# A change to a kernel

A Trainium2 kernel in Tile. Each change is traced through the code before it is run; then its result is given, and at the end why.

## The inputs

From the reference program:

~~~python
D_MODEL = 1024
BATCH = 1
SEQ = 256
DEPTH = 2
HEAD_DIM = 64
NSA_HEADS = 8
NSA_GROUPS = 2
CMP_BLOCK = 32
CMP_STRIDE = 16
CMP_HIDDEN = 256
SEL_BLOCK = 64
SEL_TOPK = 8
NSA_WINDOW = 512
SWA_HEADS = 8
SWA_GROUPS = 2
SWA_WINDOW = 128
FOX_HEADS = 8
FOX_GATE_BIAS = 3.0
Q_BLOCK = 128
REL_BUCKETS = 32
REL_MAX_DIST = 128
D_FF = 2816
N_BRANCH = 3
LN_EPS = 1e-5
DN_ALPHA = (2 * DEPTH) ** 0.25
DN_BETA = (8 * DEPTH) ** -0.25
W_A = NSA_HEADS * HEAD_DIM
KV_A = NSA_GROUPS * HEAD_DIM
W_B = SWA_HEADS * HEAD_DIM
KV_B = SWA_GROUPS * HEAD_DIM
W_C = FOX_HEADS * HEAD_DIM
D_IN = W_A + 6 * KV_A + 3 * NSA_HEADS + W_B + 2 * KV_B + 3 * W_C + FOX_HEADS
N_MIXERS = 2
SSD_D_INNER = 2 * D_MODEL
SSD_HEAD_DIM = 64
SSD_N_HEADS = SSD_D_INNER // SSD_HEAD_DIM
SSD_N_GROUPS = 4
SSD_HEADS_PER_GROUP = SSD_N_HEADS // SSD_N_GROUPS
SSD_D_STATE = 128
SSD_D_CONV = 4
SSD_CHUNK = 128
SSD_CONV_DIM = SSD_D_INNER + 2 * SSD_N_GROUPS * SSD_D_STATE
ATT_HEAD_DIM = 64
ROPE_THETA = 500000.0
def setup_inputs(seed=0):
    out = dict(first_inputs(seed))
    for name, value in second_inputs(seed + 1).items():
        if name != "x":
            out[name + "_2"] = value
    return out
def setup_inputs(seed=0):
    import zlib
    import numpy as np
    out = dict(_drawn_inputs(seed))
    spreads = {}
    factors = {'cmp_pe_k': 28.302,
     'cmp_pe_v': 5.167,
     'swa_sinks': 7.675,
     'fox_b_f': 39.64,
     'b_gate': 51.826,
     'ssd_conv_b_2': 3.151,
     'ssd_d_2': 30.103,
     'ssd_norm_w_2': 5.033,
     'moe_b_router_group_2': 18.366,
     'moe_b_router_expert_2': 6.492}
    for name, (base, spread) in spreads.items():
        noise = np.random.default_rng([zlib.crc32(name.encode()), seed]).standard_normal(out[name].shape)
        drawn = base * np.exp(spread * noise) if base else spread * noise
        out[name] = jnp.asarray(drawn.astype(out[name].dtype))
    for name, factor in factors.items():
        out[name] = (out[name] * factor).astype(out[name].dtype)
    return out
~~~

## The kernel

This version passes the check below. Parts that the changes do not touch are left out, as marked.

~~~python
import math
from contextlib import ExitStack, contextmanager
import numpy as np
import concourse.bass as bass
import concourse.tile as tile
from concourse import mybir
from concourse._compat import with_exitstack
F32 = mybir.dt.float32
F32R = mybir.dt.float32r
I32 = mybir.dt.int32
AF = mybir.ActivationFunctionType
ALU = mybir.AluOpType
AX = mybir.AxisListType
PSUM = bass.MemoryType.PSUM
D = 1024
S = 256
KC = D // 128
# ... lines 18 to 22 left out
ALPHA = float((2 * DEPTH) ** 0.25)
# ... lines 24 to 31 left out
def tile_stack(ctx: ExitStack, tc: tile.TileContext, a: dict, out: bass.AP, stop=None, start=None, phases=None):
    nc = tc.nc
    def pool(name, bufs, space=bass.MemoryType.SB, side=None):
        return tc.tile_pool(name=name, bufs=bufs, space=space, side=side, reuse_waits="tile")
    const = ctx.enter_context(pool(name="const", bufs=1))
    wraw = ctx.enter_context(pool(name="wraw", bufs=5))
    xp = ctx.enter_context(pool(name="xp", bufs=1))
    def raw_tile(shape, name="w"):
        return wraw.tile(shape, F32, tag="w", name=name)
# ... lines 41 to 46 left out
    def split(w, shape):
# ... lines 48 to 51 left out
        nc.vector.tensor_tensor(out=lo, in0=w, in1=hi.bitcast(F32), op=ALU.subtract)
# ... lines 53 to 57 left out
    def load_cols(src, c0, n=256):
        t = raw_tile([128, KC, n])
        nc.sync.dma_start(out=t, in_=src[:, c0:c0 + n].rearrange("(c p) m -> p c m", p=128))
        return t
    def load_rows(src, r0, n=2):
        t = raw_tile([128, n, D])
        nc.sync.dma_start(out=t, in_=src[r0 * 128:(r0 + n) * 128, :].rearrange("(c p) m -> p c m", p=128))
        return t
    def mm3(o, wh, wl, xh, xl, first, last, skip=False):
        nc.tensor.matmul(out=o, lhsT=wh, rhs=xh, start=first, stop=False, skip_group_check=skip)
        nc.tensor.matmul(out=o, lhsT=wh, rhs=xl, start=False, stop=False, skip_group_check=skip)
        nc.tensor.matmul(out=o, lhsT=wl, rhs=xh, start=False, stop=last, skip_group_check=skip)
# ... lines 70 to 87 left out
    def load_params(pp, pq):
# ... lines 89 to 92 left out
        base = 0
# ... lines 94 to 98 left out
        for name, ap, n in rows:
            pcol[name] = base
            done = 0
            while done < n:
                ti, r = divmod(base + done, 128)
# ... lines 104 to 106 left out
            base += n
# ... lines 108 to 116 left out
    X = {}
    def x_tile(key, shape=(128, KC, S), dtype=F32R):
        return xp.tile(list(shape), dtype, tag="x" + key, name="x" + key)
    def new_x():
        X["h"], X["l"] = x_tile("h"), x_tile("l")
    def split_x(c):
        nc.scalar.activation(out=X["h"][:, c, :], in_=xT[:, c, :], func=AF.Copy)
        nc.vector.tensor_tensor(out=X["l"][:, c, :], in0=xT[:, c, :], in1=X["h"][:, c, :].bitcast(F32), op=ALU.subtract)
    def table(name):
        tc.keep_in_program_order(nc.scalar.preload_act_table_set(name))
    def last_chunks(accs, ks, first):
        def f(c):
            cs = slice(c * 128, (c + 1) * 128)
            for n, (wh, wl, mh, ml) in enumerate(ks):
# ... lines 131 to 133 left out
    def finish(accs, last, scale, g, b, write=None):
        with pool(name="lnps", bufs=1, space=PSUM) as lps, pool(name="lnr", bufs=1, side="right") as lr, \
# ... lines 136 to 140 left out
            for c in range(KC):
# ... lines 142 to 147 left out
                nc.vector.tensor_tensor(out=rT[:, c, :], in0=rT[:, c, :], in1=st[:, 0, :], op=ALU.subtract)
# ... lines 149 to 156 left out
            nc.vector.scalar_tensor_tensor(out=v, in0=sv, scalar=eps_t[scale], in1=nw, op0=ALU.add, op1=ALU.subtract)
# ... lines 158 to 163 left out
            for c in range(KC):
                nc.vector.tensor_tensor(out=rT[:, c, :], in0=rT[:, c, :], in1=st[:, 1, :], op=ALU.subtract)
            if write is None:
                new_x()
            for c in range(KC):
# ... lines 169 to 174 left out
                nc.scalar.activation(out=X["h"][:, c, :], in_=y, func=AF.Identity, bias=b(c), scale=1.0)
                nc.vector.scalar_tensor_tensor(out=X["l"][:, c, :], in0=y, scalar=b(c), in1=X["h"][:, c, :].bitcast(F32),
                                               op0=ALU.add, op1=ALU.subtract)
# ... lines 178 to 183 left out
    def ffn(l, w1, w2, g, b, setup=None):
        with split_pool(6), pool(name="accps", bufs=1, space=PSUM) as aps, \
# ... lines 186 to 191 left out
            def down(j):
                wd = raw["d", j // 2]
                return split(wd[:, j % 2, :], [128, D]) + hs.pop(j)
# ... lines 195 to 200 left out
            def gate_up(js):
                gus = [gps.tile([128, 2, S], F32, tag="gu", name="gu") for _ in js]
                ws = [(gus[k], i, split(raw[key, j // 2][:, :, (j % 2) * 128:(j % 2 + 1) * 128], [128, KC, 128]))
                      for k, j in enumerate(js) for i, key in enumerate(("g", "u"))]
                for part in ((ws,) if len(js) > 1 else (ws[:1], ws[1:])):
                    for c in range(KC):
                        for gu, i, (wh, wl) in part:
                            mm3(gu[:, i, :], wh[:, c, :], wl[:, c, :], X["h"][:, c, :], X["l"][:, c, :],
                                first=(c == 0 and (i == 0 or len(js) == 1)), last=(c == KC - 1), skip=True)
                for gu, j in zip(gus, js):
# ... lines 211 to 218 left out
                    nc.vector.tensor_tensor(out=h_lo, in0=h, in1=h_hi.bitcast(F32), op=ALU.subtract)
# ... lines 220 to 249 left out
    def log_sigmoid(pool, x, shape):
        q = log1p_exp_neg_abs(pool, x, shape, "ls")
        r = pool.tile(shape, F32, tag="lsr", name="lsr")
        nc.vector.scalar_tensor_tensor(out=r, in0=x, scalar=0.0, in1=q, op0=ALU.min, op1=ALU.subtract)
# ... lines 254 to 264 left out
    def bias_tile(pool, h):
        t = pool.tile([128, S], F32, tag="bias", name="bias", bufs=3)
        src = btab[0:1, 0:1]
        nc.scalar.dma_start(out=t, in_=bass.AP(tensor=src.tensor, offset=src.offset + h * TW + 127, ap=[[16 * TW - 1, 128], [1, S]]))
        return t
    def setup_mix(pp, pq):
# ... lines 271 to 273 left out
        nc.scalar.dma_start(out=nsink, in_=a["swa_sinks"].rearrange("l h -> (l h)").unsqueeze(0).to_broadcast([128, DEPTH * 8]))
        nc.vector.tensor_scalar(out=nsink, in0=nsink, scalar1=-1.0, scalar2=None, op0=ALU.mult)
        nc.vector.memset(fbias, 0.0)
        for l in range(DEPTH):
            nc.scalar.dma_start(out=fbias[24:32, l:l + 1], in_=a["fox_b_f"][l].unsqueeze(1))
            for i, n in enumerate(("cmp_pe_k", "cmp_pe_v")):
# ... lines 280 to 295 left out
        nc.scalar.dma_start(out=btab, in_=frow.rearrange("h j -> (h j)").unsqueeze(0).to_broadcast([128, 16 * TW]))
# ... lines 297 to 301 left out
    def token_mix(l):
        w_in, w_gate, w_out = a["w_in"][l], a["w_gate"][l], a["w_out"][l]
        with split_pool(SPLITS), ExitStack() as st:
# ... lines 305 to 313 left out
            def load(src, c0, n=256):
                t = raw_tile([128, KC, n])
                nc.sync.dma_start(out=t, in_=src[:, c0:c0 + n].rearrange("(c p) m -> p c m", p=128))
                return t
            def proj(wh, wl, m=128):
                ps = pps.tile([128, S], F32, tag="pp", name="pp")
                for c in range(KC):
                    mm3(ps[0:m], wh[:, c], wl[:, c], X["h"][:, c, :], X["l"][:, c, :], first=(c == 0), last=(c == KC - 1))
                return ps
            def proj_cols(t, c0, n=128):
                wh, wl = split(t[:, :, c0:c0 + n], [128, KC, n])
                return proj(wh, wl, n)
            def split_pair(t0, t1, c0):
                hi = hl["p"].tile([128, KC, 2, 64], F32R, tag="wh", name="wh")
                lo = hl["p"].tile([128, KC, 2, 64], F32R, tag="wl", name="wl")
                for g, (t, c) in enumerate(((t0, c0[0]), (t1, c0[1]))):
                    w = t[:, :, c:c + 64]
                    nc.scalar.activation(out=hi[:, :, g, :], in_=w, func=AF.Copy)
                    nc.vector.tensor_tensor(out=lo[:, :, g, :], in0=w, in1=hi[:, :, g, :].bitcast(F32), op=ALU.subtract)
# ... lines 333 to 359 left out
            def blocks(t, c0, i):
                b = ap_.tile([128, 16, 30], F32, name=f"blk{i}")
                for g in range(2):
                    hi, lo = split_pair(t, t, (c0 + g * 64, c0 + g * 64))
                    ps = proj(hi.rearrange("p c g d -> p c (g d)"), lo.rearrange("p c g d -> p c (g d)"))
                    for hf in range(2):
                        pr = slice(hf * 64, hf * 64 + 64)
                        nc.vector.tensor_tensor(
                            out=b[pr, :, g * 15:(g + 1) * 15].rearrange("p i n -> p n i"),
                            in0=ps[pr, hf * 16:hf * 16 + 240].rearrange("p (n i) -> p n i", i=16),
                            in1=pe[pr, l, i, :].unsqueeze(1).to_broadcast([64, 15, 16]), op=ALU.add)
# ... lines 371 to 397 left out
            def compress(i, nm):
                hps = scp.tile([30, 256], F32, tag="sc", name="hid")
                w1 = a[f"cmp_{nm}_w1"][l].rearrange("(h i d) m -> h d i m", h=2, d=64)
                for q in range(2):
                    t = raw_tile([128, 8, 256])
                    for hf in range(2):
                        nc.sync.dma_start(out=t[hf * 64:hf * 64 + 64], in_=w1[hf][:, q * 8:(q + 1) * 8, :])
# ... lines 405 to 416 left out
                hT = wk.tile([128, 2, 2, 4, 32], F32, tag="hidT", name="hidT", bufs=1)
                nc.gpsimd.memset(hT, 0.0)
                for c in range(2):
                    nc.vector.tensor_copy(out=hT[:, c, :, :, 0:15],
                                          in_=pt[:, c, :].rearrange("p (g n) -> p g n", g=2).unsqueeze(2).to_broadcast([128, 2, 4, 15]))
                w2 = wk.tile([128, 2, 64], F32, tag="cw2", name="cw2", bufs=1)
                nc.sync.dma_start(out=w2, in_=a[f"cmp_{nm}_w2"][l].rearrange("(c p) m -> p c m", p=128))
                return hT, w2
            hT, w2 = compress(0, "k")
# ... lines 426 to 428 left out
            for g in range(2):
                for c in range(2):
                    nc.tensor.matmul(out=ps[g * 64:g * 64 + 64], lhsT=w2[:, c, :], rhs=hT[:, c, g, 0, 0:15], start=(c == 0), stop=(c == 1))
# ... lines 432 to 434 left out
            hT, w2 = compress(1, "v")
# ... lines 436 to 438 left out
            for g in range(2):
                for c in range(2):
                    nc.tensor.matmul(out=ps[:, g, :], lhsT=hT[:, c, g].rearrange("p j n -> p (j n)"), rhs=w2[:, c, :],
# ... lines 442 to 446 left out
            for g in range(2):
# ... lines 448 to 457 left out
                nc.vector.reduce_max(out=m, in_=sv.rearrange("p i j n -> p (i j) n"), axis=AX.X)
                mb = m.rearrange("p (i j) -> p i j", i=2).unsqueeze(3).to_broadcast([128, 2, 4, 15])
                nc.vector.tensor_tensor(out=sv, in0=sv, in1=mb, op=ALU.subtract)
                nc.scalar.activation(out=sv, in_=sv, func=AF.Exp)
                nc.vector.tensor_tensor(out=sv, in0=sv, in1=cmask.unsqueeze(2).to_broadcast([128, 2, 4, 15]), op=ALU.mult)
                r = wk.tile([128, 8], F32, tag="cr", name="cr")
                nc.vector.reduce_sum(out=r, in_=sv.rearrange("p i j n -> p (i j) n"), axis=AX.X)
# ... lines 465 to 468 left out
                nc.vector.tensor_tensor(out=sv, in0=sv, in1=rv.unsqueeze(3).to_broadcast([128, 2, 4, 15]), op=ALU.mult)
# ... lines 470 to 473 left out
            def attend(q, kz, bias, sink=None, gate=None, extra=None):
# ... lines 475 to 482 left out
                for i, (sl, b) in enumerate(((slice(0, 128), bias[:, 128:256]), (slice(128, 384), bias))):
# ... lines 484 to 486 left out
                if sink is not None:
                    es = wk.tile([128, 2], F32, tag="es", name="es", bufs=3)
                    nc.vector.tensor_scalar(out=es, in0=m[:, 0:2], scalar1=sink, scalar2=None, op0=ALU.subtract)
# ... lines 490 to 502 left out
            def pv(po, jobs):
                n = len(jobs[0])
                for i in range(n):
                    for part in range(2):
                        for g in range(2):
                            v0, v1, pT = jobs[g][i]
                            o = po[g * 64:g * 64 + 64]
                            if part == 0:
                                nc.tensor.matmul(out=o, lhsT=v0, rhs=pT[:, 0:S], start=(i == 0), stop=(i == n - 1 and v1 is None), skip_group_check=True)
                            elif v1 is not None:
                                nc.tensor.matmul(out=o[:, 128:256], lhsT=v1, rhs=pT[:, S:384], start=False, stop=(i == n - 1), skip_group_check=True)
            def out_pair(po, oh, ol, j):
                nc.scalar.activation(out=oh[:, j, :], in_=po, func=AF.Copy)
                nc.vector.tensor_tensor(out=ol[:, j, :], in0=po, in1=oh[:, j, :].bitcast(F32), op=ALU.subtract)
# ... lines 517 to 519 left out
            def branch_gate(r):
                gt = ap_.tile([128, KC, S], F32, tag="gt", name="gt", bufs=2)
                for q in range(4):
                    t = load(w_gate, r * D + q * 256)
                    for i in range(2):
                        c = q * 2 + i
                        ps = proj_cols(t, i * 128)
                        nc.scalar.activation(out=gt[:, c, :], in_=ps, func=AF.Tanh, bias=bg[:, l, r * KC + c:r * KC + c + 1], scale=0.5)
                return gt
            def branch_out(r, w, pair, oh, ol, gt, done=None):
                for q in range(2):
# ... lines 531 to 537 left out
                    for i in range(2):
                        wh, wl = split(t[:, :, i * 256:(i + 1) * 256], [128, 4, 256])
                        for k in range(2):
# ... lines 541 to 545 left out
                            if r == 0:
                                nc.vector.scalar_tensor_tensor(out=mg[:, c, :], in0=gt[:, c, :], scalar=1.0, in1=ps, op0=ALU.add, op1=ALU.mult)
                            else:
                                nc.vector.scalar_tensor_tensor(out=gt[:, c, :], in0=gt[:, c, :], scalar=1.0, in1=ps, op0=ALU.add, op1=ALU.mult)
                                nc.vector.tensor_tensor(out=mg[:, c, :], in0=mg[:, c, :], in1=gt[:, c, :], op=ALU.add)
# ... lines 551 to 553 left out
            for j in range(4):
                jobs = []
                for g in range(2):
# ... lines 557 to 559 left out
                    for br, (kz, v) in enumerate(((kz_s, v_s), (kz_w, v_w))):
# ... lines 561 to 566 left out
            gt = branch_gate(0)
            branch_out(0, a["w_br_a"][l], True, oh, ol, gt)
# ... lines 569 to 585 left out
            gt = branch_gate(1)
            branch_out(1, a["w_br_b"][l], True, oh, ol, gt)
# ... lines 588 to 602 left out
            nc.tensor.matmul(out=ps, lhsT=lf[:, 0, :], rhs=tri, start=True, stop=False, skip_group_check=True)
            nc.tensor.matmul(out=ps[:, 128:256], lhsT=lf[:, 1, :], rhs=tri[:, 0:128], start=False, stop=True, skip_group_check=True)
            nc.vector.tensor_scalar(out=ncum[0:8], in0=ps, scalar1=-1.0, scalar2=None, op0=ALU.mult)
            oh, ol = o_tiles()
            for j in range(4):
                jobs = []
                for g in range(2):
                    h = j * 2 + g
                    pT = attend(q_c[:, j, :], kz_c[:, h, :], causal, extra=(ident[:, h:h + 1].to_broadcast([128, 128]), ncum))
# ... lines 612 to 615 left out
            gt = branch_gate(2)
# ... lines 617 to 625 left out
            def done(c):
# ... lines 627 to 629 left out
                nc.vector.tensor_tensor(out=ml, in0=mg[:, c, :], in1=mh.bitcast(F32), op=ALU.subtract)
# ... lines 631 to 633 left out
            branch_out(2, a["w_br_c"][l], False, oh, ol, gt, done)
# ... lines 635 to 645 left out
    def setup_ssd():
        d = a["ssd_d_2"][0].rearrange("(j t) -> t j", t=2)
        for t in range(2):
            nc.scalar.dma_start(out=dcol[t * 64:t * 64 + 64], in_=d[t].unsqueeze(0).to_broadcast([64, 16]))
        nc.vector.tensor_scalar(out=dcol, in0=dcol, scalar1=0.5, scalar2=None, op0=ALU.mult)
        nc.scalar.dma_start(out=arow, in_=a["ssd_a_log_2"].to_broadcast([128, HS]))
# ... lines 652 to 655 left out
    def project(pp, t, c0, n=128):
        wh, wl = split(t[:, :, c0:c0 + n], [128, KC, n])
        ps = pp.tile([128, S], F32, tag="pp", name="pp")
        for c in range(KC):
            mm3(ps[0:n], wh[:, c], wl[:, c], X["h"][:, c, :], X["l"][:, c, :], first=(c == 0), last=(c == KC - 1))
# ... lines 661 to 670 left out
    def ssd(g, b):
        w_in, w_out = a["ssd_w_in_2"][0], a["ssd_w_out_2"][0]
        with split_pool(SPLITS), ExitStack() as st:
# ... lines 674 to 680 left out
            yps = st2.enter_context(pool(name="yps", bufs=2, space=PSUM))
# ... lines 682 to 695 left out
            nc.vector.tensor_tensor(out=da, in0=dt, in1=arow.unsqueeze(1).to_broadcast([128, 2, HS]), op=ALU.mult)
# ... lines 697 to 707 left out
            nc.tensor.matmul(out=ps, lhsT=da[:, 0, :], rhs=tri, start=True, stop=False, skip_group_check=True)
            nc.tensor.matmul(out=ps[:, 128:256], lhsT=da[:, 1, :], rhs=tri[:, 0:128], start=False, stop=True, skip_group_check=True)
            nc.vector.tensor_copy(out=csT[0:HS], in_=ps)
            def conv(ps, c, dst):
# ... lines 712 to 718 left out
                nc.vector.scalar_tensor_tensor(out=dst, in0=e, scalar=1.0, in1=acc, op0=ALU.add, op1=ALU.mult)
# ... lines 720 to 735 left out
            def mix(j):
# ... lines 737 to 740 left out
                nc.vector.tensor_tensor(out=xr, in0=pt.rearrange("p i (h d) -> p i h d", h=2),
                                        in1=dth[:, :, 2 * j:2 * j + 2].unsqueeze(3).to_broadcast([128, 2, 2, 64]), op=ALU.mult)
                ms = []
                for k in range(2):
                    h = 2 * j + k
                    ps = bcp.tile([128, S], F32, tag="bc", name="bc")
                    nc.tensor.matmul(out=ps, lhsT=ident[:, h:h + 1].to_broadcast([128, 128]), rhs=csT, start=True, stop=True)
                    e = wk.tile([128, 384], F32, tag="e", name="e", bufs=3)
                    nc.vector.tensor_scalar(out=e[:, 0:256], in0=ps, scalar1=cs[:, 0, h:h + 1], scalar2=0.0, op0=ALU.subtract, op1=ALU.min)
                    nc.vector.tensor_scalar(out=e[:, 256:384], in0=ps[:, 128:256], scalar1=cs[:, 1, h:h + 1], scalar2=0.0,
                                            op0=ALU.subtract, op1=ALU.min)
# ... lines 752 to 754 left out
                yp = yps.tile([128, S], F32, tag="y", name="yp")
                for part in range(2):
                    for k in range(2):
                        o = yp[k * 64:k * 64 + 64]
                        if part == 0:
                            nc.tensor.matmul(out=o, lhsT=xr[:, 0, k, :], rhs=ms[k][:, 0:256], start=True, stop=False, skip_group_check=True)
                        else:
                            nc.tensor.matmul(out=o[:, 128:256], lhsT=xr[:, 1, k, :], rhs=ms[k][:, 256:384], start=False, stop=True,
                                             skip_group_check=True)
                nc.vector.scalar_tensor_tensor(out=y[:, j, :], in0=xs[:, j, :], scalar=dcol[:, j:j + 1], in1=yp, op0=ALU.mult, op1=ALU.add)
# ... lines 765 to 783 left out
            for k in range(GS):
# ... lines 785 to 792 left out
                for j in range(4 * k, 4 * k + 4):
# ... lines 794 to 798 left out
                    nc.vector.tensor_tensor(out=yl, in0=y[:, j, :], in1=yh.bitcast(F32), op=ALU.subtract)
# ... lines 800 to 807 left out
    def dilated(g_, b_):
        wq, wo = a["attn_w_qkv_2"][0], a["attn_w_o_2"][0]
        with split_pool(SPLITS), ExitStack() as st:
# ... lines 811 to 825 left out
            nc.scalar.dma_start(out=pi, in_=a["positions_2"].to_broadcast([128, S]))
# ... lines 827 to 831 left out
            nc.vector.tensor_scalar(out=kk, in0=kk, scalar1=12582912.0, scalar2=None, op0=ALU.subtract)
# ... lines 833 to 837 left out
            nc.vector.tensor_scalar(out=kk, in0=cosf, scalar1=math.pi, scalar2=-2.0 * math.pi, op0=ALU.is_gt, op1=ALU.mult)
# ... lines 839 to 847 left out
            def load128(c0):
                t = raw_tile([128, KC, 128])
                nc.sync.dma_start(out=t, in_=wq[:, c0:c0 + 128].rearrange("(c p) m -> p c m", p=128))
                return t
            def rope(ps, scale, dst=None, kz=None):
# ... lines 853 to 859 left out
                if dst is not None:
                    nc.vector.tensor_tensor(out=dst, in0=f, in1=t, op=ALU.add)
# ... lines 862 to 871 left out
            for j in range(4):
                qs, ks, vs = [], [], []
                for p in range(3):
                    c0 = p * 1536 + j * 128
                    q = wk.tile([128, S], F32, tag=f"q{p}", name="q")
                    rope(project(pps, load128(c0), 0), 0.125, dst=q)
                    kz = kzs[(j % 2) * 3 + p]
                    rope(project(pps, load128(c0 + 512), 0), 1.0, kz=kz)
                    ps = project(pps, load128(c0 + 1024), 0)
# ... lines 881 to 891 left out
                for k in range(2):
                    m = wk.tile([128, 16], F32, tag="m", name="m")
                    ss = []
                    for p in range(3):
# ... lines 896 to 899 left out
                        for i, (sl, bs) in enumerate(((slice(0, 128), masks[:, p, 128:256]), (slice(128, 384), masks[:, p, :]))):
                            nc.vector.tensor_tensor_reduce(out=s[:, sl], in0=sc[:, sl], in1=bs, scale=-1.0,
# ... lines 902 to 904 left out
                    for p in range(3):
                        for i, sl in enumerate((slice(0, 128), slice(128, 384))):
# ... lines 907 to 912 left out
                    for p in range(3):
                        for i, sl in enumerate((slice(0, 128), slice(128, 384))):
# ... lines 915 to 919 left out
                        nc.scalar.activation(out=pT, in_=pt, func=AF.Copy)
                        js.append(pT)
                    pts.append(js)
                po = pop.tile([128, S], F32, tag="po", name="po")
                for p in range(3):
                    for part in range(2):
                        for k in range(2):
                            o = po[k * 64:k * 64 + 64]
                            v = vs[p][:, part, k * 64:k * 64 + 64]
                            if part == 0:
                                nc.tensor.matmul(out=o, lhsT=v, rhs=pts[k][p][:, 0:256], start=(p == 0), stop=False, skip_group_check=True)
                            else:
                                nc.tensor.matmul(out=o[:, 128:256], lhsT=v, rhs=pts[k][p][:, 256:384], start=False, stop=(p == 2),
                                                 skip_group_check=True)
                nc.scalar.activation(out=oh[:, j, :], in_=po, func=AF.Copy)
                nc.vector.tensor_tensor(out=ol[:, j, :], in0=po, in1=oh[:, j, :].bitcast(F32), op=ALU.subtract)
            st2.close()
            acp = st.enter_context(pool(name="dacc", bufs=1, space=PSUM))
            accs = [acp.tile([128, 2, S], F32, name=f"dacc{i}") for i in range(4)]
            ops = []
            for j in range(4):
                if j % 2 == 0:
                    w = load_rows(wo, j)
                ops.append(split(w[:, j % 2, :], [128, D]) + (oh[:, j, :], ol[:, j, :]))
            finish(accs, last_chunks(accs, ops, True), 1.0, g_, b_)
    NE, CAP, HID, NOV = 32, 64, 512, 7
    AHEAD = 11
    MOREQ = 8
    U32 = mybir.dt.uint32
    iota = const.tile([128, 64], F32, name="iota")
    rw = const.tile([128, DEPTH, KC, 36], F32, name="rw")
    rb = const.tile([36, DEPTH], F32, name="rb")
    def setup_moe():
        nc.scalar.dma_start(out=iota, in_=a["c_iota"])
        for l in range(DEPTH):
            nc.scalar.dma_start(out=rw[:, l, :, 0:4], in_=a["moe_w_router_group_2"][l].rearrange("(c p) m -> p c m", p=128))
            nc.scalar.dma_start(out=rw[:, l, :, 4:36], in_=a["moe_w_router_expert_2"][l].rearrange("(c p) m -> p c m", p=128))
            nc.scalar.dma_start(out=rb[0:4, l:l + 1], in_=a["moe_b_router_group_2"][l].unsqueeze(1))
            nc.scalar.dma_start(out=rb[4:36, l:l + 1], in_=a["moe_b_router_expert_2"][l].unsqueeze(1))
    def moe(l, g_, b_, write=None):
        w_g, w_u, w_d = a["moe_w_gate_2"][l], a["moe_w_up_2"][l], a["moe_w_down_2"][l]
        with split_pool(1), ExitStack() as st:
            acp = st.enter_context(pool(name="eacc", bufs=1, space=PSUM))
            accs = [acp.tile([128, 2, S], F32, name=f"eacc{i}") for i in range(4)]
            st3 = st.enter_context(ExitStack())
            big = st3.enter_context(pool(name="moeb", bufs=1))
            wk = st3.enter_context(pool(name="moew", bufs=2))
            rt = st3.enter_context(pool(name="moer", bufs=1))
            mp = st3.enter_context(pool(name="em", bufs=2, space=PSUM))
            st4 = st.enter_context(ExitStack())
            ahead = [st4.enter_context(pool(name=f"ahead{i}", bufs=1)) for i in range(AHEAD)]
            gup = st4.enter_context(pool(name="egu", bufs=1, space=PSUM))
            def T(shape, name, dtype=F32):
                return rt.tile(shape, dtype, name=name)
            turn = [-1]
            wh, wl = split(rw[:, l], [128, KC, 36])
            ps = mp.tile([36, S], F32, tag="m", name="lgp")
            for c in range(KC):
                mm3(ps, wh[:, c, :], wl[:, c, :], X["h"][:, c, :], X["l"][:, c, :], first=(c == 0), last=(c == KC - 1))
            lf = T([36, S], "lf")
            nc.scalar.activation(out=lf, in_=ps, func=AF.Identity, bias=rb[:, l:l + 1], scale=1.0)
            pt = mp.tile([128, 2, 36], F32, tag="m", name="lgt")
            for i in range(2):
                nc.tensor.transpose(pt[:, i, :], lf[:, i * 128:(i + 1) * 128], ident[0:36, 0:36])
            lg = T([128, 2, 36], "lg")
            nc.vector.tensor_copy(out=lg, in_=pt)
            def top(x, name):
                v, ix, f = T([128, 2, 8], name + "v"), T([128, 2, 8], name + "i", U32), T([128, 2, 8], name + "f")
# ... lines 988 to 992 left out
            gl = T([128, 2, 8], "gl")
# ... lines 994 to 996 left out
            ge = T([128, 2, 4], "ge")
            nc.vector.tensor_tensor(out=ge, in0=lg[:, :, 0:4], in1=gv[:, :, 0:1].to_broadcast([128, 2, 4]), op=ALU.subtract)
            nc.scalar.activation(out=ge, in_=ge, func=AF.Exp)
            gw = T([128, 2], "gw")
            nc.vector.reduce_sum(out=gw, in_=ge, axis=AX.X)
            nc.vector.reciprocal(out=gw, in_=gw)
            go = T([128, 2, 4], "go")
            for i in range(2):
                nc.vector.tensor_scalar(out=go[:, i, :], in0=iota[:, 0:4], scalar1=gi[:, i, 0:1], scalar2=None, op0=ALU.is_equal)
            el = T([128, 2, 8], "el")
            lt = T([128, 2, 8, 4], "lt")
            for i in range(2):
                nc.vector.tensor_tensor(out=lt[:, i], in0=lg[:, i, 4:36].rearrange("p (g j) -> p j g", g=4),
                                        in1=go[:, i, :].unsqueeze(1).to_broadcast([128, 8, 4]), op=ALU.mult)
            nc.vector.reduce_sum(out=el.rearrange("p i j -> p (i j)"), in_=lt.rearrange("p i j g -> p (i j) g"), axis=AX.X)
            ev, ei = top(el, "e")
            w2 = T([128, 2, 2], "w2")
            nc.vector.tensor_tensor(out=w2, in0=ev[:, :, 0:2], in1=ev[:, :, 0:1].to_broadcast([128, 2, 2]), op=ALU.subtract)
            nc.scalar.activation(out=w2, in_=w2, func=AF.Exp)
            wsum = T([128, 2], "wsum")
            nc.vector.reduce_sum(out=wsum, in_=w2, axis=AX.X)
            nc.vector.reciprocal(out=wsum, in_=wsum)
            nc.vector.tensor_tensor(out=wsum, in0=wsum, in1=gw, op=ALU.mult)
            nc.vector.tensor_tensor(out=w2, in0=w2, in1=wsum.unsqueeze(2).to_broadcast([128, 2, 2]), op=ALU.mult)
            eid = T([128, 2, 2], "eid")
            for i in range(2):
                nc.vector.tensor_scalar(out=eid[:, i, :], in0=ei[:, i, 0:2], scalar1=1.0, scalar2=None, op0=ALU.mult)
                nc.vector.scalar_tensor_tensor(out=eid[:, i, :], in0=gi[:, i, 0:1].to_broadcast([128, 2]), scalar=8.0, in1=eid[:, i, :],
                                               op0=ALU.mult, op1=ALU.add)
            xt = big.tile([128, 2, D], F32, name="xtok")
            for i in range(2):
                for q in range(2):
                    pt = mp.tile([128, 4, 128], F32, tag="m", name="xtp")
                    for c in range(4):
                        nc.tensor.transpose(pt[:, c, :], xT[:, q * 4 + c, i * 128:(i + 1) * 128], ident)
                    nc.scalar.activation(out=xt[:, i, q * 512:(q + 1) * 512], in_=pt.rearrange("p c t -> p (c t)"), func=AF.Copy)
            mk = T([128, 2, NE], "mk")
            gt = T([128, 2, NE], "gt")
            for i in range(2):
                a1 = wk.tile([128, NE], F32, tag="a1", name="a1")
                nc.vector.tensor_scalar(out=mk[:, i, :], in0=iota[:, 0:NE], scalar1=eid[:, i, 0:1], scalar2=None, op0=ALU.is_equal)
                nc.vector.tensor_scalar(out=a1, in0=iota[:, 0:NE], scalar1=eid[:, i, 1:2], scalar2=None, op0=ALU.is_equal)
                nc.vector.tensor_scalar(out=gt[:, i, :], in0=mk[:, i, :], scalar1=w2[:, i, 0:1], scalar2=None, op0=ALU.mult)
                nc.vector.scalar_tensor_tensor(out=gt[:, i, :], in0=a1, scalar=w2[:, i, 1:2], in1=gt[:, i, :], op0=ALU.mult, op1=ALU.add)
                nc.vector.tensor_tensor(out=mk[:, i, :], in0=mk[:, i, :], in1=a1, op=ALU.add)
            ps = mp.tile([128, 3, NE], F32, tag="m", name="rkp")
            allones = tri[:, 128:256]
            nc.tensor.matmul(out=ps[:, 0, :], lhsT=tri[:, 0:128], rhs=mk[:, 0, :], start=True, stop=True)
            nc.tensor.matmul(out=ps[:, 1, :], lhsT=tri[:, 0:128], rhs=mk[:, 1, :], start=True, stop=False)
            nc.tensor.matmul(out=ps[:, 1, :], lhsT=allones, rhs=mk[:, 0, :], start=False, stop=True)
            nc.tensor.matmul(out=ps[:, 2, :], lhsT=allones, rhs=mk[:, 0, :], start=True, stop=False)
            nc.tensor.matmul(out=ps[:, 2, :], lhsT=allones, rhs=mk[:, 1, :], start=False, stop=True)
            rk = T([128, 2, NE], "rk")
            nc.vector.tensor_tensor(out=rk, in0=ps[:, 0:2, :], in1=mk, op=ALU.mult)
            nc.vector.tensor_scalar(out=rk, in0=rk, scalar1=-1.0, scalar2=None, op0=ALU.add)
            cnt = T([128, NE], "cnt")
            nov = T([128, NE], "nov")
            fst = T([128, NE], "fst")
            nc.vector.tensor_copy(out=cnt, in_=ps[:, 2, :])
            nc.vector.tensor_scalar(out=nov, in0=cnt, scalar1=float(CAP), scalar2=None, op0=ALU.is_gt)
            for k in (2, 3):
                nc.vector.scalar_tensor_tensor(out=nov, in0=cnt, scalar=float(k * CAP), in1=nov, op0=ALU.is_gt, op1=ALU.add)
            nc.vector.tensor_tensor_scan(out=fst, data0=allones[:, 0:NE], data1=nov, initial=0.0, op0=ALU.mult, op1=ALU.add)
            ib = T([1, 8], "ib", I32)
            fb = T([128, 8], "fb")
            nc.vector.tensor_copy(out=fb[:, 7:8], in_=fst[:, NE - 1:NE])
            nc.vector.tensor_tensor(out=fst, in0=fst, in1=nov, op=ALU.subtract)
            sel = T([128, NOV, NE], "sel")
            s2 = T([128, NOV, NE], "s2")
            bs = [128, NOV, NE]
            ibv = iota[:, 0:NOV].unsqueeze(2).to_broadcast(bs)
            nc.vector.tensor_tensor(out=s2, in0=ibv, in1=fst.unsqueeze(1).to_broadcast(bs), op=ALU.subtract)
            nc.vector.tensor_scalar(out=sel, in0=s2, scalar1=0.0, scalar2=None, op0=ALU.is_ge)
            lt2 = T([128, NOV, NE], "lt2")
            nc.vector.tensor_tensor(out=lt2, in0=s2, in1=nov.unsqueeze(1).to_broadcast(bs), op=ALU.is_lt)
            nc.vector.tensor_tensor(out=sel, in0=sel, in1=lt2, op=ALU.mult)
            nc.vector.tensor_scalar(out=s2, in0=s2, scalar1=float(CAP), scalar2=float(CAP), op0=ALU.mult, op1=ALU.add)
            nc.vector.tensor_tensor(out=s2, in0=s2, in1=sel, op=ALU.mult)
            base = T([128, NOV], "base")
            nc.vector.reduce_sum(out=base, in_=s2, axis=AX.X)
            nc.vector.tensor_tensor(out=lt2, in0=sel, in1=iota[:, 0:NE].unsqueeze(1).to_broadcast(bs), op=ALU.mult)
            nc.vector.reduce_sum(out=fb[:, 0:NOV], in_=lt2, axis=AX.X)
            nc.vector.tensor_copy(out=ib, in_=fb[0:1, :])
            rkb = T([128, 2, 8], "rkb")
            gtb = T([128, 2, 8], "gtb")
            nc.vector.memset(rkb, 0.0)
            nc.vector.memset(gtb, 0.0)
            for i in range(2):
                for src, dst in ((rk, rkb), (gt, gtb)):
                    nc.vector.tensor_tensor(out=lt2, in0=sel, in1=src[:, i, :].unsqueeze(1).to_broadcast(bs), op=ALU.mult)
                    nc.vector.reduce_sum(out=dst[:, i, 0:NOV], in_=lt2, axis=AX.X)
                nc.vector.tensor_tensor(out=rkb[:, i, 0:NOV], in0=rkb[:, i, 0:NOV], in1=base, op=ALU.subtract)
            def run(os, ogs, loads, n, first, last):
                P = n * CAP
                wg, wu, wd = loads
                xg = wk.tile([128, KC, 128], F32, tag="xg", name="xg", bufs=1)
                for q in range(2):
                    ps = mp.tile([128, 4, 128], F32, tag="m", name="xgp")
                    for c in range(4):
                        for i in range(2):
                            nc.tensor.matmul(out=ps[:, c, 0:P], lhsT=xt[:, i, (q * 4 + c) * 128:(q * 4 + c + 1) * 128], rhs=os[i],
                                             start=(i == 0), stop=(i == 1))
                    nc.vector.tensor_copy(out=xg[:, q * 4:q * 4 + 4, 0:P], in_=ps[:, :, 0:P])
                ogp = mp.tile([128, S], F32, tag="m", name="ogp")
                for i in range(2):
                    nc.tensor.transpose(ogp[0:P, i * 128:(i + 1) * 128], ogs[i], ident)
                og = wk.tile([128, S], F32, tag="og", name="og", bufs=1)
                nc.scalar.activation(out=og[0:P], in_=ogp[0:P], func=AF.Copy)
                gps = gup.tile([128, HID], F32, tag="g", name="gps")
                ups = gup.tile([128, HID], F32, tag="u", name="ups")
                for h in range(2):
                    for w, o in ((wg, gps), (wu, ups)):
                        for c in range(4):
                            for e in range(n):
                                nc.tensor.matmul(out=o[e * CAP:(e + 1) * CAP], lhsT=xg[:, h * 4 + c, e * CAP:(e + 1) * CAP],
                                                 rhs=w[e][h][:, c, :], start=(h + c == 0), stop=(h == 1 and c == 3), skip_group_check=True)
                t = wk.tile([128, HID], F32, tag="t", name="t", bufs=1)
                nc.scalar.activation(out=t[0:P], in_=gps[0:P], func=AF.Tanh, scale=0.5)
                nc.vector.scalar_tensor_tensor(out=t[0:P], in0=t[0:P], scalar=1.0, in1=gps[0:P], op0=ALU.add, op1=ALU.mult)
                nc.vector.tensor_tensor(out=t[0:P], in0=t[0:P], in1=ups[0:P], op=ALU.mult)
                ht = mp.tile([128, 4, 128], F32, tag="m", name="htp")
                for c in range(4):
                    nc.tensor.transpose(ht[:, c, 0:P], t[0:P, c * 128:(c + 1) * 128], ident[0:P, 0:P])
                hT = wk.tile([128, 4, 128], F32, tag="hT", name="hT", bufs=1)
                nc.vector.tensor_copy(out=hT[:, :, 0:P], in_=ht[:, :, 0:P])
                y = wk.tile([128, D], F32, tag="y", name="y", bufs=1)
                for hf in range(2):
                    yp = mp.tile([128, 512], F32, tag="m", name="yp")
                    for c in range(4):
                        for e in range(n):
                            nc.tensor.matmul(out=yp[e * CAP:(e + 1) * CAP], lhsT=hT[:, c, e * CAP:(e + 1) * CAP],
                                             rhs=wd[e][c // 2][:, c % 2, hf * 512:(hf + 1) * 512], start=(c == 0), stop=(c == 3),
                                             skip_group_check=True)
                    nc.scalar.activation(out=y[0:P, hf * 512:(hf + 1) * 512], in_=yp[0:P], func=AF.Copy, scale=0.5)
                def combine(c):
                    nc.tensor.matmul(out=accs[c // 2][:, c % 2, :], lhsT=y[0:P, c * 128:(c + 1) * 128], rhs=og[0:P],
                                     start=(first and c % 2 == 0), stop=last, skip_group_check=True)
                if last:
                    return combine
                for c in range(KC):
                    combine(c)
            def next_tile(shape):
                turn[0] += 1
                k = turn[0] % (AHEAD + 7)
                if k < 5:
                    return raw_tile(shape)
                if k < AHEAD + 5:
                    return ahead[k - 5].tile(shape, F32, tag="a", name="wa")
                return x_tile("hl"[k - AHEAD - 5], shape, F32)
            def load(ws):
                wg, wu, wd = [], [], []
                for e in ws:
                    wg.append([]), wu.append([]), wd.append([])
                for h in range(2):
                    for k, dst in ((0, wg), (1, wu)):
                        for e, w in enumerate(ws):
                            t = next_tile([128, 4, HID])
                            nc.sync.dma_start(out=t, in_=w[k][h * 512:(h + 1) * 512, :].rearrange("(c p) m -> p c m", p=128))
                            dst[e].append(t)
                for h in range(2):
                    for e, w in enumerate(ws):
                        t = next_tile([128, 2, D])
                        nc.sync.dma_start(out=t, in_=w[2][h * 256:(h + 1) * 256, :].rearrange("(c p) m -> p c m", p=128))
                        wd[e].append(t)
                return wg, wu, wd
            def pair(q):
                ld = load([(w_g[e], w_u[e], w_d[e]) for e in (2 * q, 2 * q + 1)])
                os, ogs = [], []
                for i in range(2):
                    o = wk.tile([128, 2, CAP], F32, tag=f"ot{i}", name="ot")
                    nc.vector.tensor_tensor(out=o, in0=iota[:, 0:CAP].unsqueeze(1).to_broadcast([128, 2, CAP]),
                                            in1=rk[:, i, 2 * q:2 * q + 2].unsqueeze(2).to_broadcast([128, 2, CAP]), op=ALU.is_equal)
                    og = wk.tile([128, 2, CAP], F32, tag=f"ogt{i}", name="ogt")
                    nc.vector.tensor_tensor(out=og, in0=o, in1=gt[:, i, 2 * q:2 * q + 2].unsqueeze(2).to_broadcast([128, 2, CAP]), op=ALU.mult)
                    os.append(o.rearrange("p e s -> p (e s)"))
                    ogs.append(og.rearrange("p e s -> p (e s)"))
                return run(os, ogs, ld, 2, q == 0, q == NE // 2 - 1)
            def more():
                total = nc.values_load(ib[0:1, 7:8], min_val=0, max_val=NOV)
                with tc.If(total > 0):
                    with tc.For_i(0, total, 1) as b:
                        ex = nc.sync.value_load(ib[0:1, bass.ds(b, 1)], min_val=0, max_val=NE - 1)
                        ld = load([tuple(w[bass.ds(ex, 1)].rearrange("o r m -> (o r) m") for w in (w_g, w_u, w_d))])
                        os, ogs = [], []
                        for i in range(2):
                            o = wk.tile([128, CAP], F32, tag=f"ov{i}", name="ov")
                            og = wk.tile([128, CAP], F32, tag=f"ogv{i}", name="ogv")
                            nc.vector.tensor_scalar(out=o, in0=iota[:, 0:CAP], scalar1=rkb[:, i, bass.ds(b, 1)], scalar2=None, op0=ALU.is_equal)
                            nc.vector.tensor_scalar(out=og, in0=o, scalar1=gtb[:, i, bass.ds(b, 1)], scalar2=None, op0=ALU.mult)
                            os.append(o)
                            ogs.append(og)
                        run(os, ogs, ld, 1, False, False)
            for q in range(NE // 2):
                last = pair(q)
                if q == MOREQ:
                    more()
            st4.close()
            finish(accs, last, 1.0, g_, b_, write)
    def dump():
        with pool(name="ops", bufs=2, space=PSUM) as ops, pool(name="osb", bufs=1) as osb:
            for t in range(2):
                o = osb.tile([128, D], F32, tag="o", name="o")
                for q in range(2):
                    ps = ops.tile([128, 4, 128], F32, tag="o", name="ops")
                    for i in range(4):
                        nc.tensor.transpose(ps[:, i, :], xT[:, q * 4 + i, t * 128:(t + 1) * 128], ident)
                    nc.vector.tensor_copy(out=o[:, q * 512:(q + 1) * 512], in_=ps.rearrange("p a b -> p (a b)"))
                nc.sync.dma_start(out=out[t * 128:(t + 1) * 128, :], in_=o)
    def at(point):
        if phases is not None:
            phases.append((point, nc.get_next_instruction_name()))
        if stop == point:
            dump()
            raise Stop()
    with pool(name="inp", bufs=2) as inp, pool(name="inps", bufs=2, space=PSUM) as ips:
        new_x()
        xin = inp.tile([128, 2, D], F32, name="xin", bufs=1)
        nc.sync.dma_start(out=xin, in_=a["x"][0].rearrange("(t p) d -> p t d", p=128))
        for c in range(KC):
            ps = ips.tile([128, S], F32, tag="xin", name="xps")
            for t in range(2):
# ... lines 1218 to 1255 left out
def constants():
# ... lines 1257 to 1263 left out
    t = np.arange(256).reshape(2, 128).T
# ... lines 1265 to 1273 left out
    c["c_dmask"] = np.stack([np.where((dt >= 0) & (dt <= w) & (dt % dl == 0), 0.0, NEG)
                             for w, dl in ((128, 1), (512, 4), (2048, 16))], axis=1).astype(np.float32)
# ... lines 1276 to 1286 left out
    c["c_freq"] = np.stack([np.where(turn, inv[r % 8], 0.0), np.where(turn, np.where(r < 8, -1.0, 1.0), 0.0),
                            turn.astype(np.float32), (~turn).astype(np.float32)], axis=1).astype(np.float32)
# ... lines 1289 to 1309 left out
~~~

## The check

Each version is built for the chip and then run in the instruction-level simulator with its race detector on. The run must end, and the outputs must be finite and agree with the reference within bounds. A version can fail by a data race, a semaphore race, a deadlock, NaN or inf, wrong values, a read of memory that it has not written, or a refusal by the build. The simulator fills memory that was never written with NaN and refuses most reads of bytes that still belong to an earlier tile. Tile gives a tile its slot at its first write; tiles of one tag take their slots in the order in which the code first writes them, while other ready work may be reordered; a deadlock over slots is found when the kernel is built.

## Change 1, to the kernel above

~~~diff
--- before.py
+++ after.py
@@ -944,7 +944,7 @@
             finish(accs, last_chunks(accs, ops, True), 1.0, g_, b_)
     NE, CAP, HID, NOV = 32, 64, 512, 7
     AHEAD = 11
-    MOREQ = 8
+    MOREQ = 15
     U32 = mybir.dt.uint32
     iota = const.tile([128, 64], F32, name="iota")
     rw = const.tile([128, DEPTH, KC, 36], F32, name="rw")
~~~

### Trace

1. The diff has one hunk. `MOREQ = 8` becomes `MOREQ = 15`, read only at `if q == MOREQ:`. It moves the call `more()` from after `pair(8)` to after `pair(15)`. Touched in consequence, among others: the `turn` rotation over raw, `ahead` and x tiles; the `wk` tags `xg`, `og`, `t`, `hT`, `y` (all bufs=1); the `m` tag in PSUM (bufs=2); and the accumulators `accs`.

2. Is `more()` still called? `for q in range(NE // 2)` runs q = 0..15, so q == 15 is the final trip and the call happens once, before `st4.close()`. The pools `ahead` and `gup` are open then. That part holds.

3. Rotation of weight tiles. A pair loads 2·2·2 = 8 gate/up tiles plus 4 down tiles, 12 in all, and the cycle is `AHEAD + 7` = 18. Before the change, `more()` started at turn 108, k = 0, and its six tiles used k = 0..5. Now 192 tiles come first, so k = 192 mod 18 = 12, and its six tiles use k = 12..17: `ahead[7]` to `ahead[10]`, then `x_tile("h")` and `x_tile("l")`.

4. Do those shapes fit? Gate/up tiles are [128, 4, 512] and down tiles [128, 2, 1024], each 2048 fp32 = 8192 bytes per partition. The x tile is [128, 8, 256], also 8192 bytes. The x slots had already been handed over at k = 16 and 17 in earlier pairs. The previous users of these slots are tiles whose matmuls are all issued inside their `run`, so nothing later in the code keeps them. This closes.

5. The flags. For the first trip, q = 0: `first` is True, and combine is run for all c in `for c in range(KC)`. For middle q = 8, both flags are False and combine also runs at once. For q = 15, `last` is True, so `if last: return combine` leaves before that loop. The eight matmuls reading `y[0:P, ...]` and `og[0:P]` are not yet issued; they are issued only through `finish(accs, last, ...)`.

6. Does `more()` disturb accumulation in `accs`? Its run has first=False, last=False, so start=False and stop=False. The start at q = 0 for even c cleared the bank bits, and these matmuls add. The closing combine of pair 15 still adds after them with stop=True. Arithmetic alone would be right.

7. What about the tiles the closure holds? `y = wk.tile([128, D], F32, tag="y", name="y", bufs=1)` and `og = wk.tile([128, S], F32, tag="og", name="og", bufs=1)` have one slot each. Pair 15's `y` takes the slot at the activation from `yp`, and its last readers are the combines in `finish`. Inside `more()`, `run` creates a new `og` and writes it with `nc.scalar.activation(out=og[0:P], in_=ogp[0:P], func=AF.Copy)`. That write needs the slot, which is freed only after every accessor of pair 15's `og`, the deferred combines included.

8. Could the scheduler hoist the deferred combines ahead of the loop? They write `accs[c // 2][:, c % 2, :]`, which the loop body's combines also write, earlier in the code. The deferred matmul therefore depends on the loop's matmul on the same accumulator. The loop's matmul reads the new `y` and new `og`. The cycle is: new `og` write → release of old `og` → deferred combine → loop combine on `accs` → new `og` write. The `If` block is also scheduled as one unit, so the deferred matmuls cannot be placed inside it.

9. Does a zero trip count rescue it? `with tc.If(total > 0)` is a runtime condition, while slots are given at build time, so the body's tiles need slots whatever the counts are. With MOREQ at 8, pair 8's combines were all issued before `more()`, so no such cycle existed.

10. Other bufs=1 tags of `wk`: `xg`, `t` and `hT` have their last readers inside pair 15's `run`. The `m` PSUM tiles are likewise drained inside it. The lines of `finish` that call `last` are left out, but they lie after `more()` in any case, since the call to `finish` follows the loop.

11. Weighing: the slot cycle on `og`, repeated on `y`, exists on every schedule, and is met while the kernel is being built, ahead of any value check. No competing fault appeared in the rotation, shapes or accumulate flags. The forecast is a deadlock over slots.

Verdict before the run: it deadlocks (chance of passing: 4 in 100).

### Result

The version deadlocked.

~~~text
DeadlockException: Deadlock detected!
Tile og_21823 (needed by I-21757, BassTileConditionalBlock from kernel.py::1176) is waiting for a slot of tag 'og' (without tag= or offset=, a tile's tag is its name) of pool 'moew' (bufs=1); all of that tag's slots are held by og_21675.
Tile w_22286 (needed by I-22287, InstDMACopy from kernel.py::850) is waiting for a slot of tag 'w' (without tag= or offset=, a tile's tag is its name) of pool 'wraw' (bufs=5); all of that tag's slots are held by w_22089, w_22128, w_22168, w_22207, w_22246.
If the tiles on a line above must be live at the same time, raise bufs= for their tag or give some of them another tag.
  line 1306, in kernel: with tile.TileContext(nc) as tc:
~~~

## Trying a fix

Steps 7 and 8 found it: og_21675 is pair 15's single `og`, og_21823 the overflow block's; w_22286 is a later `load128`. Pair 15's `og` and `y` need storage the block never claims: one `wraw` tile, with no larger `moew`.

~~~diff
--- before.py
+++ after.py
@@ -1101,5 +1101,6 @@
                 for i in range(2):
                     nc.tensor.transpose(ogp[0:P, i * 128:(i + 1) * 128], ogs[i], ident)
-                og = wk.tile([128, S], F32, tag="og", name="og", bufs=1)
+                keep = raw_tile([128, D + S]) if last else None
+                og = keep[:, D:D + S] if last else wk.tile([128, S], F32, tag="og", name="og", bufs=1)
                 nc.scalar.activation(out=og[0:P], in_=ogp[0:P], func=AF.Copy)
                 gps = gup.tile([128, HID], F32, tag="g", name="gps")
@@ -1120,5 +1121,5 @@
                 hT = wk.tile([128, 4, 128], F32, tag="hT", name="hT", bufs=1)
                 nc.vector.tensor_copy(out=hT[:, :, 0:P], in_=ht[:, :, 0:P])
-                y = wk.tile([128, D], F32, tag="y", name="y", bufs=1)
+                y = keep[:, 0:D] if last else wk.tile([128, D], F32, tag="y", name="y", bufs=1)
                 for hf in range(2):
                     yp = mp.tile([128, 512], F32, tag="m", name="yp")
~~~

Pair 15's raw tiles are gate/up weights, free after matmuls that do not need `og`. One then holds 5120 of 8192 bytes until the deferred combines; the block uses k = 12..17, no raw slot, so the cycle opens without added space. Four raw slots remain meanwhile. The risk is a left-out line, such as one in `finish`, that depends on the fifth, or a fault hidden behind the deadlock; neither looks likely. Chance of passing: 84 in 100.

The patched version passed the check.

The run confirms that pair 15's `og` and `y` in one `wraw` tile end the deadlock, with `MOREQ = 15` kept; the patched version was not run on a chip. The patch cures the fault for the check. It gives up one raw slot until the deferred combines end, and pair 15's `og` write now waits for a weight tile's release. Neither hunk was tested alone; no other printed place needs mending.

## Why change 1 failed

Tile releases a slot only after all accessors of its tile, and schedules an `If` block as one unit; accesses to the same `accs` regions keep their order in the code. The message shows the block's wait for the `og` slot that pair 15 holds; the order on `accs` that closes the cycle follows from the code. Before the change, pair 8 had `last` false, so its `for c in range(KC)` loop issued every combine before `more()`, and nothing deferred held a slot that the block needed.

On a chip. The build stops while the instructions are being ordered, so no program exists and nothing reaches a chip.

The trace in hindsight. Steps 5, 7 and 8 decided it. The recount holds: 16 pairs of 12 tiles give 192, and 192 mod 18 is 12, so the block's six tiles use k = 12 to 17; before the change 108 mod 18 was 0. The failing build settles the wait on `og`; the cycle on `y` follows from the code, is not named in the message, and was not tested apart from it. Step 10 touched the left-out part of `finish`, yet only the printed position of its call was needed. The patched version ran with agreeing values, which fits step 6; whether the inputs give the overflow loop a trip is not shown.

To carry over. When a block that needs slots of some tag is moved past a call that returns a closure, check whether tiles that the closure has yet to access hold slots that the block needs and whether any of the closure's accesses must follow the block's own.
